# A change to a kernel

A Trainium2 kernel in Tile. Each change is traced through the code before it is run; then its result is given, and at the end why.

## The inputs

From the reference program:

~~~python
D_MODEL = 2048
BATCH = 1
SEQ = 256
DEPTH = 2
N_EVEN = (DEPTH + 1) // 2
N_ODD = DEPTH // 2
DN_ALPHA = (2.0 * DEPTH) ** 0.25
DN_BETA = (8.0 * DEPTH) ** -0.25
LN_EPS = 1e-5
CS_BLOCK = 128
POOL_WIDTH = D_MODEL // 2
POOL_WINDOWS = (2, 4, 8, 16)
POOL_GROUPS = len(POOL_WINDOWS)
POOL_GROUP_DIM = POOL_WIDTH // POOL_GROUPS
SB_HEADS = 8
SB_HEAD_DIM = (D_MODEL - POOL_WIDTH) // SB_HEADS
SB_WIDTH = SB_HEADS * SB_HEAD_DIM
SB_BLOCK = 128
EVEN_IN = POOL_WIDTH + 3 * SB_WIDTH
EVEN_MIX = POOL_WIDTH + SB_WIDTH
SGU_WIDTH = D_MODEL
SGU_GROUPS = 8
SGU_GROUP_DIM = SGU_WIDTH // SGU_GROUPS
SGU_CHUNK = 128
ODD_IN = 2 * SGU_WIDTH
FFN_DIM = 5632
N_EXPERTS = 8
TOP_K = 2
EXPERT_DIM = 1408
kernel_name = 'hybrid_pool_stickbreak_sgu_moe_deepnorm'
_first_inputs = setup_inputs
_narrow_inputs = setup_inputs
~~~

The reference program's inputs, by name, type and shape:

~~~text
x: float32 [1, 256, 2048]
even_w_in: float32 [1, 2048, 4096]
even_pool_w: float32 [1, 4, 256, 256]
even_pool_scale: float32 [1, 1024]
even_w_out: float32 [1, 2048, 2048]
even_ln1_g: float32 [1, 2048]
even_ln1_b: float32 [1, 2048]
even_ffn_w_gu: float32 [1, 2048, 11264]
even_ffn_w_down: float32 [1, 5632, 2048]
even_ln2_g: float32 [1, 2048]
even_ln2_b: float32 [1, 2048]
odd_w_in: float32 [1, 2048, 4096]
odd_sgu_ln_g: float32 [1, 2048]
odd_sgu_ln_b: float32 [1, 2048]
odd_sgu_w: float32 [1, 8, 128, 128]
odd_sgu_b: float32 [1, 8, 128]
odd_w_out: float32 [1, 2048, 2048]
odd_ln1_g: float32 [1, 2048]
odd_ln1_b: float32 [1, 2048]
odd_router: float32 [1, 2048, 8]
odd_moe_w_gu: float32 [1, 8, 2048, 2816]
odd_moe_w_down: float32 [1, 8, 1408, 2048]
odd_ln2_g: float32 [1, 2048]
odd_ln2_b: float32 [1, 2048]
~~~

## The kernel

This version passes the check below.

~~~python
import math
from contextlib import ExitStack
from functools import partial
import numpy as np
import concourse.bass as bass
import concourse.tile as tile
from concourse import mybir
F32 = mybir.dt.float32
F32R = mybir.dt.float32r
BF16 = mybir.dt.bfloat16
I32 = mybir.dt.int32
AF = mybir.ActivationFunctionType
ALU = mybir.AluOpType
AX = mybir.AxisListType
P = 128
D = 2048
KC = D // P
NT = 2
CB = 512
NCB = D // CB
WINDOWS = (2, 4, 8, 16)
NEXP = 8
FF_BLOCKS = 5632 // CB
EXP_W = (512, 512, 384)
EXP_KC = 1408 // P
ALPHA = 4.0 ** 0.25
EPS = 1e-5
PIECE = 4
HALF = 2
RSQRT_MAGIC = float(0x5F3759DF)
C_IDENT = 0
C_LT = 128
C_ONE = 256
C_IOTA1 = 384
C_IOTA8 = 512
C_MAIN = 520
C_NSUF = C_MAIN
C_NONE = C_NSUF + 128
C_NEG = C_NONE + 128
C_BAND = C_NEG + 128
C_ALL = C_BAND + 4 * 384
def make_consts():
    c = np.zeros((P, C_ALL), np.float32)
    i = np.arange(P)
    c[:, C_IDENT:C_IDENT + P] = np.eye(P)
    c[:, C_NSUF:C_NSUF + P] = np.where(i[:, None] >= i[None, :], -1.0, 0.0)
    c[:, C_NONE:C_NONE + P] = -1.0
    c[:, C_NEG:C_NEG + P] = np.where(i[:, None] >= i[None, :], -1e30, 0.0)
    c[:, C_LT:C_LT + P] = i[:, None] < i[None, :]
    c[:, C_ONE:C_ONE + P] = 1.0
    c[:, C_IOTA1:C_IOTA1 + P] = i[None, :] + 1
    c[:, C_IOTA8:C_IOTA8 + NEXP] = np.arange(NEXP)[None, :] - NEXP
    pos = np.arange(2 * P)
    for g, w in enumerate(WINDOWS):
        cnt = np.minimum(pos + 1, w).astype(np.float32)
        s, t = pos[:, None], pos[None, :]
        m = np.where((s <= t) & (s > t - w), np.float32(1.0) / cnt[None, :], np.float32(0.0))
        m = (m - np.eye(2 * P, dtype=np.float32)).astype(np.float32)
        o = C_BAND + g * 384
        c[:, o:o + 256] = m[:P]
        c[:, o + 256:o + 384] = m[P:, P:]
    return c
class Trunk:
    def __init__(self, ctx, tc, i, out):
        self.ctx, self.tc, self.nc, self.i, self.out = ctx, tc, tc.nc, i, out
    def pool(self, name, bufs=1, side=None, space=None):
        kw = {} if space is None else {"space": space}
        return self.tc.tile_pool(name=name, bufs=bufs, side=side, **kw)
    def acc(self):
        return self.pacc.tile([P, CB], F32, tag="acc", name="acc")
    def ps(self):
        return self.pps.tile([P, CB], F32, tag="ps", name="ps")
    def unit(self, name, dt=F32R, shape=None):
        return self.punit.tile(shape or [P, 8, P], dt, tag="unit", name=name)
    def after(self, ins, fence):
        if fence is not None:
            self.tc.add_manual_dep(ins.ins, fence.ins.name, mybir.DependencyInfo(
                mybir.DependencyClass.NoSync, mybir.DependencyReason.DATA), reason="order")
    def load(self, src, w=CB):
        nc = self.nc
        fence = self.plan.pop(0) if self.plan else None
        src = src.rearrange("p (k n) -> p k n", n=w)
        kc = src.shape[1]
        raw = self.praw.tile([P, kc, w], F32, tag="raw", name="raw")
        wh = self.pw.tile([P, kc, w], F32R, tag="wh", name="wh")
        wl = self.pw.tile([P, kc, w], F32R, tag="wl", name="wl")
        nc.sync.dma_start(raw, src)
        nc.scalar.copy(wh, raw)
        self.after(nc.vector.tensor_tensor(wl, raw, wh.bitcast(F32), ALU.subtract), fence)
        return wh, wl, kc
    def loads(self, src, w=CB):
        return [self.load(src[kg], w) for kg in range(src.shape[0])]
    def mm3(self, acc, xh, xl, wh, wl, first, last):
        mm = self.nc.tensor.matmul
        mm(acc, xh, wh, start=first, stop=False)
        mm(acc, xh, wl, start=False, stop=False)
        mm(acc, xl, wh, start=False, stop=last)
    def heads_first(self, groups, lhs, t):
        acc, mm = self.acc(), self.nc.tensor.matmul
        n = sum(g[2] for g in groups)
        k0, late = 0, []
        def remainders():
            for k, wl in late:
                mm(acc, lhs(k, t)[0], wl, start=False, stop=k == n - 1)
            late.clear()
        for wh, wl, kc in groups:
            now = []
            for j in range(kc):
                xh, xl = lhs(k0 + j, t)
                mm(acc, xh, wh[:, j, :], start=k0 + j == 0, stop=False)
                mm(acc, xl, wh[:, j, :], start=False, stop=False)
                now.append((k0 + j, wl[:, j, :]))
            remainders()
            late += now
            k0 += kc
        remainders()
        return acc
    def blocks(self, groups, lhs, tiles, w=CB, between=None, at=8):
        accs = {t: self.acc() for t in tiles}
        n = sum(g[2] for g in groups)
        k0 = 0
        for wh, wl, kc in groups:
            for s in range(0, kc, HALF):
                for t in tiles:
                    for j in range(s, min(s + HALF, kc)):
                        k = k0 + j
                        xh, xl = lhs(k, t)
                        self.mm3(accs[t][:, :w], xh, xl, wh[:, j, :], wl[:, j, :], k == 0, k == n - 1)
                self.step_fill()
                if between is not None and k0 + s + HALF >= at:
                    between()
                    between = None
            k0 += kc
        return accs
    def step_fill(self):
        if self.fill:
            stage = self.fill.pop(0)
            if stage is not None:
                stage()
    def block(self, groups, lhs, t, w=CB, between=None, at=8):
        return self.blocks(groups, lhs, [t], w, between, at)[t]
    def split_evac(self, src, hi, lo):
        self.nc.scalar.copy(hi, src)
        return self.nc.vector.tensor_tensor(lo, src, hi.bitcast(F32), ALU.subtract)
    def transpose4(self, src, n=4):
        ps = self.ps()
        for j in range(n):
            self.nc.tensor.transpose(ps[:, j * P:(j + 1) * P], src[:, j * P:(j + 1) * P], self.ident)
        return ps
    def load_gb(self, g, b):
        res = []
        for v in (g, b):
            cols = []
            for half in range(2):
                r = self.unit("gb", F32, [P, 1024])
                self.nc.sync.dma_start(r, v[half * 1024:(half + 1) * 1024].partition_broadcast(P))
                cols += [r[:, :CB], r[:, CB:]]
            res.append(cols)
        return res
    def stats_tile(self):
        return self.psm.tile([P, NCB, 6], F32, tag="stats", name="stats", bufs=4)
    def rstd(self, stats):
        nc, s = self.nc, self.psm
        mv = s.tile([P, 2], F32, tag="mv", name="mv", bufs=4)
        y = s.tile([P, 1], F32, tag="lny", name="lny", bufs=4)
        nc.vector.bn_aggr(mv, stats)
        v = s.tile([P, 1], F32, tag="lnv", name="lnv", bufs=4)
        w = s.tile([P, 1], F32, tag="lnw", name="lnw", bufs=4)
        q = s.tile([P, 1], F32, tag="lnq", name="lnq", bufs=4)
        nc.vector.tensor_scalar(v, mv[:, 1:2], EPS, None, ALU.add)
        nc.vector.tensor_scalar(y.bitcast(I32), v.bitcast(I32), -0.5, RSQRT_MAGIC, ALU.mult, ALU.add)
        nc.vector.tensor_scalar(w, v, -0.5, None, ALU.mult)
        for _ in range(3):
            nc.vector.scalar_tensor_tensor(q, y, w, y, ALU.mult, ALU.mult)
            self.last = nc.vector.scalar_tensor_tensor(y, q, 1.5, y, ALU.add, ALU.mult)
        return mv[:, 0:1], y
    def nmr(self, mean, rstd):
        r = self.psm.tile([P, 1], F32, tag="nmr", name="nmr", bufs=4)
        self.nc.vector.scalar_tensor_tensor(r, mean, -1.0, rstd, ALU.mult, ALU.mult)
        return r
    def ln_apply(self, x, mean, rstd, G, B, out=None):
        v = self.nc.vector
        out = x if out is None else out
        v.scalar_tensor_tensor(out, x, mean, G, ALU.subtract, ALU.mult)
        v.scalar_tensor_tensor(out, out, rstd, B, ALU.mult, ALU.add)
    def add_stats(self, t, n, acc, stats, first):
        nc = self.nc
        hs = self.h[t][:, n * CB:(n + 1) * CB]
        if first:
            nc.vector.scalar_tensor_tensor(hs, hs, ALPHA, acc, ALU.mult, ALU.add)
        else:
            nc.vector.tensor_tensor(hs, hs, acc, ALU.add)
        if stats is not None:
            nc.vector.bn_stats(stats[:, n, :], hs)
    def ln_to_lhs(self, t, stats, which, xT):
        nc = self.nc
        mean, rstd = self.rstd(stats)
        self.plan += [self.last] * (6 if t else 2)
        nmr = self.nmr(mean, rstd) if t else None
        gc, bc = self.lncols[:, 2 * which, :], self.lncols[:, 2 * which + 1, :]
        for half in range(2):
            xh = self.unit("xh")
            xl = self.unit("xl")
            for q in range(2):
                n = half * 2 + q
                hs = self.h[t][:, n * CB:(n + 1) * CB]
                if t:
                    nc.scalar.activation(hs, hs, AF.Identity, bias=nmr, scale=rstd)
                else:
                    nc.vector.tensor_scalar(hs, hs, mean, rstd, ALU.subtract, ALU.mult)
                ps = self.transpose4(hs).rearrange("p (c t) -> p c t", c=4)
                f = self.pln.tile([P, 4, P], F32, tag="lnT", name="lnT")
                for j in range(4):
                    c = n * 4 + j
                    nc.scalar.activation(f[:, j, :], ps[:, j, :], AF.Identity, bias=bc[:, c:c + 1],
                                         scale=gc[:, c:c + 1])
                self.split_evac(f, xh[:, q * 4:q * 4 + 4, :], xl[:, q * 4:q * 4 + 4, :])
            xT[t, half] = (xh, xl)
    def finish_h(self, G, B):
        v = self.nc.vector
        def piece(t, n, fence):
            hs = self.h[t][:, n * CB:(n + 1) * CB]
            self.after(v.tensor_tensor(hs, hs, G[n], ALU.mult), fence)
            v.tensor_tensor(hs, hs, B[n], ALU.add)
        self.todo = [(t, n, piece) for n in range(NCB) for t in range(NT)]
    def flush(self, fence, k=2):
        for _ in range(min(k, len(self.todo))):
            t, n, piece = self.todo.pop(0)
            piece(t, n, fence)
    @staticmethod
    def lhs_of(xT):
        def lhs(k, t):
            xh, xl = xT[t, k // 8]
            return xh[:, k % 8, :], xl[:, k % 8, :]
        return lhs
    def even_mixer(self):
        nc, i = self.nc, self.i
        xT = {}
        first = []
        def load_x(half, parts):
            raws = {}
            for t in range(NT):
                xT[t, half] = (self.unit("x0h"), self.unit("x0l"))
                raws[t] = self.unit("xraw", F32)
            for k in range(0, 8, 8 // parts):
                yield
                ks = slice(k, k + 8 // parts)
                for t in range(NT):
                    raw = raws[t][:, ks, :]
                    nc.sync.dma_start(raw, i["xT"][t, half].rearrange("p (k n) -> p k n", k=8)[:, ks, :])
                    hi, lo = xT[t, half]
                    self.split_evac(raw, hi[:, ks, :], lo[:, ks, :])
        w0 = i["even_w_in"][0]
        for half in range(2):
            xs = load_x(half, 4 if half == 0 else 2)
            next(xs)
            for k in range(8 * half, 8 * half + 8, 2):
                if half == 0 or k % 4 == 0:
                    next(xs, None)
                o = k % PIECE * CB
                if k == 0:
                    first += [self.load(w0[0, :, j * CB:(j + 1) * CB]) for j in range(2)]
                elif half == 0:
                    first.append(self.load(w0[k // PIECE, :, o:o + 2 * CB]))
                elif o == 0:
                    first.append(self.load(w0[k // PIECE]))
            next(xs, None)
        self.load_consts()
        lhs = self.lhs_of(xT)
        with self.pool("att", side="right") as pa:
            self.pa = pa
            self.ca = pa.tile([P, C_ALL - C_MAIN], F32, tag="ca", name="ca", bufs=1)
            self.band = self.ca[:, C_BAND - C_MAIN:]
            self.nsuf = self.ca[:, 0:P]
            self.none = self.ca[:, P:2 * P]
            self.poolw = pa.tile([P, 4, 2, 256], F32, tag="poolw", name="poolw", bufs=1)
            self.pscale = pa.tile([P, 8], F32, tag="pscale", name="pscale", bufs=1)
            self.negm = pa.tile([P, P], BF16, tag="negm", name="negm", bufs=1)
            self.identb = pa.tile([P, P], BF16, tag="identb", name="identb", bufs=1)
            self.mixA = None
            self.mixP = None
            v = {}
            qk = {}
            for n in range(8):
                groups = first if n == 0 else self.loads(i["even_w_in"][n])
                if n == 2:
                    nc.sync.dma_start(self.ca, i["consts"][:, C_MAIN:C_ALL])
                    nc.vector.tensor_copy(self.negm, self.ca[:, 2 * P:3 * P])
                    nc.vector.tensor_copy(self.identb, self.ident)
                    nc.sync.dma_start(self.poolw, i["even_pool_w"].rearrange("p (g c d) -> p g c d", g=4, c=2))
                    nc.sync.dma_start(self.pscale, i["even_pool_scale"])
                if n == 0:
                    for t in range(NT):
                        v[t] = self.unit("v", F32, [P, 1024])
                if 2 <= n < 6:
                    qk[n] = self.unit("qkT", F32, [P, 4, 2 * P])
                if n >= 6:
                    p = {}
                both = self.blocks(groups, lhs, range(NT)) if n == 0 else None
                for t in range(NT):
                    acc = both[t] if n == 0 else self.block(groups, lhs, t)
                    if n < 2:
                        nc.scalar.copy(v[t][:, n * CB:(n + 1) * CB], acc)
                    elif n < 6:
                        tok = pa.tile([P, CB], F32, tag="tok", name="tok", bufs=2)
                        nc.scalar.mul(tok, acc, 1.0 / math.sqrt(P) if n % 2 == 0 else 1.0)
                        ps = self.transpose4(tok).rearrange("p (c t) -> p c t", c=4)
                        nc.vector.tensor_copy(qk[n][:, :, t * P:(t + 1) * P], ps)
                    else:
                        p[t] = pa.tile([P, CB], F32, tag="p", name="p", bufs=3)
                        nc.scalar.copy(p[t], acc)
                        self.fill += self.pool_mixer(n - 6, t, p)
                if n in (3, 5):
                    self.fill += self.attention((n - 3) // 2, qk[n - 1], qk[n], v)
            while self.fill:
                self.step_fill()
        mixA, mixP = self.mixA, self.mixP
        def mlhs(k, t):
            m = mixA if k < 8 else mixP
            return m[t][0][:, k % 8, :], m[t][1][:, k % 8, :]
        return mlhs
    def attention(self, half, qT, kT, v):
        nc, pa = self.nc, self.pa
        if self.mixA is None:
            self.mixA = {t: (self.unit("mAh"), self.unit("mAl")) for t in range(NT)}
        W = 3 * P
        mm = nc.tensor.matmul
        Zs, As = {}, {}
        def scores(hl):
            Z = Zs[hl] = self.ps()
            mm(Z[:, 0:256], kT[:, hl, 0:P], qT[:, hl, :], start=True, stop=False, skip_group_check=True)
            mm(Z[:, 256:W], kT[:, hl, P:], qT[:, hl, P:], start=False, stop=False, skip_group_check=True)
            mm(Z[:, 0:P], self.identb, self.negm, start=False, stop=False, skip_group_check=True)
            mm(Z[:, 256:W], self.identb, self.negm, start=False, stop=False, skip_group_check=True)
            L = As[hl] = pa.tile([P, W], F32, tag="attL", name="attL", bufs=2)
            nc.scalar.activation(L, Z[:, :W], AF.Abs)
            nc.scalar.activation(L, L, AF.Exp, scale=-1.0)
            nc.scalar.activation(L, L, AF.Ln, bias=1.0)
            nc.vector.scalar_tensor_tensor(L, Z[:, :W], 0.0, L, ALU.max, ALU.add)
        def weights(hl):
            Z, L = Zs[hl], As[hl]
            mm(Z[:, :W], self.nsuf, L, start=False, stop=False, skip_group_check=True)
            mm(Z[:, P:256], self.none, L[:, 256:W], start=False, stop=True, skip_group_check=True)
            a = As[hl] = pa.tile([P, W], F32, tag="atta", name="atta", bufs=2)
            nc.scalar.activation(a, Z[:, :W], AF.Exp)
        def values(hl):
            a = As[hl]
            O = self.ps()
            head = half * 4 + hl
            hs = slice(head * P, (head + 1) * P)
            mm(O[:, 0:256], v[0][:, hs], a[:, 0:256], start=True, stop=False, skip_group_check=True)
            mm(O[:, P:256], v[1][:, hs], a[:, 256:W], start=False, stop=True, skip_group_check=True)
            for t in range(NT):
                hi, lo = self.mixA[t]
                self.split_evac(O[:, t * P:(t + 1) * P], hi[:, head, :], lo[:, head, :])
        S = [None if c == "-" else partial({"s": scores, "w": weights, "v": values}[c[0]], int(c[1])) for c in
             "s0 s1 - w0 w1 v0 s2 v1 s3 - w2 w3 v2 v3".split()]
        return S
    def pool_mixer(self, n, t, p):
        nc, pa = self.nc, self.pa
        mm = nc.tensor.matmul
        if self.mixP is None:
            self.mixP = {}
        dTs = {}
        def means(gl):
            bo = (n * 2 + gl) * 384
            ps = self.ps()
            for c in range(2):
                cs = slice(gl * 256 + c * P, gl * 256 + (c + 1) * P)
                o = ps[:, c * P:(c + 1) * P]
                if t == 0:
                    mm(o, p[0][:, cs], self.band[:, bo:bo + P], start=c == 0, stop=True, skip_group_check=True)
                else:
                    mm(o, p[0][:, cs], self.band[:, bo + P:bo + 256], start=c == 0, stop=False,
                       skip_group_check=True)
                    mm(o, p[1][:, cs], self.band[:, bo + 256:bo + 384], start=False, stop=True,
                       skip_group_check=True)
            dTs[gl] = pa.tile([P, 2, P], F32, tag="dT", name="dT", bufs=2)
            nc.scalar.copy(dTs[gl], ps[:, 0:256].rearrange("p (c t) -> p c t", c=2))
        def project(gl):
            if t not in self.mixP:
                self.mixP[t] = (self.unit("mPh"), self.unit("mPl"))
            hi, lo = self.mixP[t]
            g = n * 2 + gl
            y = self.ps()
            for d in range(2):
                for c in range(2):
                    mm(y[:, d * P:(d + 1) * P], self.poolw[:, g, c, d * P:(d + 1) * P], dTs[gl][:, c, :],
                       start=d == 0 and c == 0, stop=c == 1, skip_group_check=True)
            for d in range(2):
                ch = g * 2 + d
                sc = self.pscale[:, ch:ch + 1]
                ys = y[:, d * P:(d + 1) * P]
                nc.scalar.mul(hi[:, ch, :], ys, sc)
                nc.vector.scalar_tensor_tensor(lo[:, ch, :], ys, sc, hi[:, ch, :].bitcast(F32),
                                               ALU.mult, ALU.subtract)
        return [partial(means, 0), partial(means, 1), partial(project, 0), partial(project, 1)]
    def out_proj(self, w, lhs, g, b, router=None, norm=None):
        stats = [self.stats_tile() for _ in range(NT)]
        for n in range(NCB):
            groups = self.loads(w[n])
            if n == NCB - 1:
                G, B = self.load_gb(g, b)
            for t in range(NT):
                step = None
                if router is not None and n:
                    step = lambda: router(t, n - 1)
                elif norm is not None and t and n == NCB - 1:
                    step = lambda: norm(0, stats[0])
                acc = self.block(groups, lhs, t, between=step)
                self.add_stats(t, n, acc, stats[t], True)
                if router is not None and n == NCB - 1:
                    router(t, n)
        if norm is not None:
            norm(1, stats[1])
        return stats, G, B
    def ffn(self, xT, G, B, norm):
        nc, i = self.nc, self.i
        lhs = self.lhs_of(xT)
        stats = [self.stats_tile() for _ in range(NT)]
        with self.pool("ffn", side="right") as pf:
            def gate_up(j):
                accs = {}
                hT = {}
                for u in range(2):
                    groups = self.loads(i["even_ffn_gu"][j, u])
                    for t in range(NT):
                        accs[u, t] = (self.heads_first if j == u == t == 0 else self.block)(groups, lhs, t)
                        if j == 1 or (j == 0 and u == 1):
                            self.flush(self.lo_ins)
                        if u == 1:
                            hT[t] = self.swiglu(pf, accs[0, t], accs[1, t], CB, 4, "f")
                return hT
            def down(j, hT, last):
                groups = [self.loads(i["even_ffn_down"][j, n]) for n in range(NCB)]
                order = [(t, n) for t in range(NT) for n in range(NCB)] if last else \
                        [(t, n) for n in range(NCB) for t in range(NT)]
                G = B = None
                if last:
                    G, B = self.load_gb(i["even_ln2_g"], i["even_ln2_b"])
                for t, n in order:
                    acc = self.block(groups[n], lambda k, t: (hT[t][0][:, k, :], hT[t][1][:, k, :]), t)
                    self.add_stats(t, n, acc, stats[t] if last else None, j == 0)
                    if last and (t, n) in ((1, 0), (1, NCB - 1)):
                        norm(int(n == NCB - 1), stats[int(n == NCB - 1)])
                return G, B
            prev = None
            self.finish_h(G, B)
            self.lo_ins = None
            for j in range(FF_BLOCKS):
                hT = gate_up(j)
                if prev is not None:
                    down(j - 1, prev, False)
                prev = hT
            G, B = down(FF_BLOCKS - 1, prev, True)
        return G, B
    def swiglu(self, pf, gate, up, w, nch, tag):
        nc = self.nc
        s = self.pln.tile([P, CB], F32, tag="lnT", name="silu")
        nc.scalar.activation(s[:, :w], gate[:, :w], AF.Silu)
        nc.vector.tensor_tensor(s[:, :w], s[:, :w], up[:, :w], ALU.mult)
        ps = self.transpose4(s, nch)
        hi = pf.tile([P, 4, P], F32R, tag="hTh", name="hTh", bufs=4 if tag == "f" else 3)
        lo = pf.tile([P, 4, P], F32R, tag="hTl", name="hTl", bufs=4 if tag == "f" else 3)
        pv = ps[:, :w].rearrange("p (c t) -> p c t", c=nch)
        self.lo_ins = self.split_evac(pv, hi[:, :nch, :], lo[:, :nch, :])
        return hi, lo
    def sgu(self, xT, G0, B0):
        nc, i = self.nc, self.i
        lhs = self.lhs_of(xT)
        mix = {}
        with self.pool("sgu", side="right") as pg:
            wT = pg.tile([P, 8, P], F32, tag="sguw", name="sguw", bufs=1)
            bB = self.unit("sgub", F32)
            v = {(t, hf): pg.tile([P, 1024], F32, tag="sguv", name="sguv", bufs=4)
                 for t in range(NT) for hf in range(2)}
            mT = {}
            self.finish_h(G0, B0)
            stats = [self.stats_tile() for _ in range(NT)]
            G = B = None
            for n in range(8):
                groups = self.loads(i["odd_w_in"][n])
                if n == 1:
                    nc.sync.dma_start(wT, i["odd_sgu_w"].rearrange("p (g t) -> p g t", g=8))
                    nc.sync.dma_start(bB.rearrange("p g t -> p (g t)"), i["odd_sgu_b"].partition_broadcast(P))
                    nc.gpsimd.affine_select(wT, wT, pattern=[[0, 8], [1, P]], compare_op=ALU.is_ge, fill=0.0,
                                            base=0, channel_multiplier=-1)
                if n == 3:
                    G, B = self.load_gb(i["odd_sgu_ln_g"], i["odd_sgu_ln_b"])
                for t in range(NT):
                    acc = (self.heads_first if n == t == 0 else self.block)(groups, lhs, t)
                    if n < 4:
                        vs = v[t, n // 2][:, (n % 2) * CB:(n % 2 + 1) * CB]
                        nc.scalar.activation(vs, acc, AF.Gelu_apprx_tanh)
                        bs = nc.vector.bn_stats(stats[t][:, n, :], vs)
                        if n in (1, 2):
                            self.flush(bs)
                        if n == 3:
                            mean, rstd = self.rstd(stats[t])
                            for q in range(4):
                                vs = v[t, q // 2][:, (q % 2) * CB:(q % 2 + 1) * CB]
                                self.ln_apply(vs, mean, rstd, G[q], B[q])
                                ps = self.ps()
                                for j in range(4):
                                    c = q * 4 + j
                                    nc.tensor.matmul(ps[:, j * P:(j + 1) * P],
                                                     v[t, q // 2][:, (c % 8) * P:(c % 8 + 1) * P],
                                                     wT[:, c // 2, :], start=True, stop=True)
                                if q % 2 == 0:
                                    mT[t, q // 2] = self.unit("mT", F32)
                                nc.vector.tensor_tensor(
                                    mT[t, q // 2][:, (q % 2) * 4:(q % 2) * 4 + 4, :].rearrange(
                                        "p (g c) t -> p g c t", c=2),
                                    ps.rearrange("p (g c t) -> p g c t", g=2, c=2),
                                    bB[:, q * 2:q * 2 + 2, :].unsqueeze(2).to_broadcast([P, 2, 2, P]),
                                    ALU.add)
                    else:
                        q = n - 4
                        u = pg.tile([P, CB], F32, tag="sguu", name="sguu", bufs=1)
                        nc.scalar.activation(u, acc, AF.Gelu_apprx_tanh)
                        ps = self.transpose4(u).rearrange("p (c t) -> p c t", c=4)
                        m = self.pln.tile([P, 4, P], F32, tag="lnT", name="sgum")
                        cs = slice((q % 2) * 4, (q % 2) * 4 + 4)
                        nc.vector.tensor_tensor(m, ps, mT[t, q // 2][:, cs, :], ALU.mult)
                        if q % 2 == 0:
                            mix[t, q // 2] = (self.unit("mxh"), self.unit("mxl"))
                        hi, lo = mix[t, q // 2]
                        self.split_evac(m, hi[:, cs, :], lo[:, cs, :])
        return self.lhs_of(mix)
    def router_prep(self, pm):
        nc, i = self.nc, self.i
        self.gR = pm.tile([P, 2, P], F32, tag="Dt", name="gR", bufs=2)[:, 0, :].rearrange("p (k e) -> p k e", k=KC)
        tmp = self.pln.tile([P, KC * (NEXP + 2)], F32, tag="lnT", name="bR")
        bR = tmp[:, :KC * NEXP].rearrange("p (k e) -> p k e", k=KC)
        cols = tmp[:, KC * NEXP:].rearrange("p (a c) -> p a c", a=2)
        red = pm.tile([P, 2 * NEXP], F32, tag="rred", name="rred", bufs=1)
        self.rows = pm.tile([P, 2 * NEXP], F32, tag="rrows", name="rrows", bufs=1)
        nc.sync.dma_start(bR, i["odd_router"].rearrange("p (k e) -> p k e", k=KC))
        nc.sync.dma_start(cols, i["ln_cols"][:, 4 * KC:].rearrange("p (a c) -> p a c", a=2))
        for a, dst in ((0, self.gR), (1, bR)):
            nc.vector.tensor_tensor(dst, bR, cols[:, a, :].unsqueeze(2).to_broadcast([P, KC, NEXP]), ALU.mult)
            nc.vector.tensor_reduce(red[:, a * NEXP:(a + 1) * NEXP], dst.rearrange("p k e -> p e k"), AX.X, ALU.add)
        ps = self.ps()
        nc.tensor.matmul(ps[:, :2 * NEXP], self.c[:, C_ONE:C_ONE + P], red, start=True, stop=True)
        nc.vector.tensor_copy(self.rows, ps[:, :2 * NEXP])
        self.lg = [self.acc() for _ in range(NT)]
        nc.scalar.preload_act_table_set("natural_log_exp_and_others")
    def router_step(self, t, n):
        nc = self.nc
        ps = self.transpose4(self.h[t][:, n * CB:(n + 1) * CB])
        rT = self.pln.tile([P, CB], F32, tag="lnT", name="rT")
        nc.scalar.copy(rT, ps)
        for j in range(4):
            k = n * 4 + j
            nc.tensor.matmul(self.lg[t][:, :NEXP], rT[:, j * P:(j + 1) * P], self.gR[:, k, :],
                             start=k == 0, stop=k == KC - 1)
    def token_parts(self, src, dst, q, fence):
        cs = slice(q * CB, (q + 1) * CB)
        self.nc.scalar.copy(dst[0][:, cs], src)
        self.after(self.nc.vector.tensor_tensor(dst[1][:, cs], src, dst[0][:, cs].bitcast(F32), ALU.subtract), fence)
    def moe(self, pm, stats, G, B):
        nc, tc, i = self.nc, self.tc, self.i
        xtok = {}
        sel, pos1, gg = {}, {}, {}
        gall = pm.tile([P, 3, P], F32R, tag="gg", name="gg", bufs=1)
        nc.vector.tensor_copy(gall[:, 0, :], self.ident)
        nc.gpsimd.memset(gall[:, 1:, :].bitcast(F32), 0.0)
        mm = nc.tensor.matmul
        for t in range(NT):
            gg[t] = gall[:, 0:t + 2:t + 1, :]
        for t in range(NT):
            for half in range(2):
                xtok[t, half] = (self.unit("xth", shape=[P, 1024]), self.unit("xtl", shape=[P, 1024]))
        gates = {}
        for t in range(NT):
            mean, rstd = self.rstd(stats[t])
            if t == 0:
                self.plan += [self.last]
            nmr = self.nmr(mean, rstd)
            hs = [self.h[t][:, n * CB:(n + 1) * CB] for n in range(NCB)]
            if t:
                for n in range(NCB):
                    nc.scalar.activation(hs[n], hs[n], AF.Identity, bias=nmr, scale=rstd)
            lrow = pm.tile([P, NEXP], F32, tag="lrow", name="lrow", bufs=1)
            logits = pm.tile([P, NEXP], F32, tag="logits", name="logits", bufs=1)
            nc.vector.scalar_tensor_tensor(lrow, self.rows[:, :NEXP], nmr, self.rows[:, NEXP:],
                                           ALU.mult, ALU.add)
            nc.vector.scalar_tensor_tensor(logits, self.lg[t][:, :NEXP], rstd, lrow, ALU.mult, ALU.add)
            sel[t], gates[t] = self.top2(logits)
            if t == 0:
                for n in range(NCB):
                    self.ln_apply(hs[n], mean, rstd, G[n], B[n])
                h0 = hs
        fence = self.last
        self.plan += [fence] * 3
        self.keep_busy(8, self.c[:, :CB // 2].bitcast(BF16))
        self.after(nc.vector.tensor_tensor(hs[0], hs[0], G[0], ALU.mult), fence)
        self.after(nc.vector.tensor_tensor(hs[0], hs[0], B[0], ALU.add), fence)
        for t in range(NT):
            pp = self.ps()
            if t == 1:
                mm(pp[:, :NEXP], self.c[:, C_ONE:C_ONE + P], sel[0], start=True, stop=False)
            mm(pp[:, :NEXP], self.c[:, C_LT:C_LT + P], sel[t], start=t == 0, stop=True)
            pos1[t] = pm.tile([P, NEXP], F32, tag="pos1", name="pos1", bufs=2)
            ins = nc.vector.scalar_tensor_tensor(pos1[t], pp[:, :NEXP], 1.0, sel[t], ALU.add, ALU.mult)
            self.after(ins, fence)
        self.keep_busy(6, self.c[:, :CB // 2].bitcast(BF16))
        gat = self.gather(xtok, [pos1[t][:, 0:2] for t in range(NT)], gg, 0, 0)
        fence = self.last
        for n in range(NCB):
            if n:
                self.after(nc.vector.tensor_tensor(hs[n], hs[n], G[n], ALU.mult), fence)
                self.after(nc.vector.tensor_tensor(hs[n], hs[n], B[n], ALU.add), fence)
            self.token_parts(h0[n], xtok[0, n // 2], n % 2, fence)
            self.token_parts(hs[n], xtok[1, n // 2], n % 2, fence)
        for t in range(NT):
            gv = gg[t][:, 1, :2 * NEXP].rearrange("p (e s) -> p e s", s=2)
            nc.scalar.copy(gv[:, :, 0], gates[t])
            nc.vector.tensor_tensor(gv[:, :, 1], gates[t], gv[:, :, 0].bitcast(F32), ALU.subtract)
        cnt = self.ps()
        mm(cnt[:, :NEXP], self.c[:, C_ONE:C_ONE + P], sel[0], start=True, stop=False)
        mm(cnt[:, :NEXP], self.c[:, C_ONE:C_ONE + P], sel[1], start=False, stop=True)
        most = pm.tile([P, 1], I32, tag="most", name="most", bufs=1)
        nc.vector.tensor_reduce(most, cnt[:, :NEXP], AX.X, ALU.max)
        fstats = [self.stats_tile() for _ in range(NT)]
        for q in range(4):
            gat[3](q)
        gat[4]()
        for e in range(NEXP):
            cur = gat
            hT = self.expert_up(e, cur, e % 2)
            step = None
            if e % 2 and e + 1 < NEXP:
                gat = self.gather(xtok, [pos1[t][:, e + 1:e + 3] for t in range(NT)], gg, e + 1, 0)
                gat[4]()
                step = gat[3]
            self.expert_down(e, cur, e % 2, hT, e == 0, fstats if e == NEXP - 1 else None, step)
        G, B = self.load_gb(i["odd_ln2_g"], i["odd_ln2_b"])
        self.final_norm(fstats, G, B, self.ends)
        for t in range(NT):
            nc.scalar.copy(self.h[t][:, D - CB:], self.ends[t])
        most_v = nc.values_load(most[0:1, 0:1], min_val=0, max_val=2 * P)
        with tc.If(most_v > P):
            pr = pm.tile([P, NT, NEXP], F32, tag="pr", name="pr", bufs=1)
            for t in range(NT):
                nc.vector.tensor_copy(pr[:, t, :], pos1[t])
            with tc.For_i(0, NEXP) as e:
                gat = self.gather(xtok, [pr[:, t, 0:1] for t in range(NT)], gg, 0, P, num=1)
                gat[4]()
                for q in range(4):
                    gat[3](q)
                hT = self.expert_up(e, gat, 0)
                self.expert_down(e, gat, 0, hT, False, None)
                sh = self.pln.tile([P, NT, 3 * NEXP], F32, tag="lnT", name="sh")
                for t in range(NT):
                    gv = gg[t][:, 1, :2 * NEXP]
                    nc.vector.tensor_copy(sh[:, t, :NEXP], pr[:, t, :])
                    nc.vector.tensor_copy(sh[:, t, NEXP:], gv.bitcast(F32))
                    nc.vector.tensor_copy(pr[:, t, 0:NEXP - 1], sh[:, t, 1:NEXP])
                    nc.vector.tensor_copy(gv[:, 0:2 * NEXP - 2], sh[:, t, NEXP + 2:3 * NEXP])
            for t in range(NT):
                for n in range(NCB):
                    nc.vector.bn_stats(fstats[t][:, n, :], self.h[t][:, n * CB:(n + 1) * CB])
            self.final_norm(fstats, G, B)
    def final_norm(self, stats, G, B, ends=None):
        nc = self.nc
        mm, v = nc.tensor.matmul, nc.vector
        src = {(t, n): self.h[t][:, n * CB:(n + 1) * CB] for t in range(NT) for n in range(NCB)}
        if ends is not None:
            for t in range(NT):
                src[t, NCB - 1] = ends[t]
        own = [(0, 1), (0, 2), (1, 1)]
        rest = [(0, 3), (1, 2), (1, 3)]
        accs = {}
        for k in own:
            accs[k] = self.acc()
            mm(accs[k], self.ident, B[k[1]], start=True, stop=False)
        o2 = [self.pw.tile([P, NCB, CB], F32, tag="wh", name="o") for _ in range(NT)]
        o = {(t, n): o2[t][:, n, :] for t in range(NT) for n in range(NCB)}
        ms = [self.rstd(stats[t]) for t in range(NT)]
        nmr = [self.nmr(*m) for m in ms]
        def store(t, n):
            nc.sync.dma_start(self.out[t * P:(t + 1) * P, n * CB:(n + 1) * CB], o[t, n])
        for t in range(NT):
            self.ln_apply(src[t, 0], *ms[t], G[0], B[0], o[t, 0])
            store(t, 0)
        for t, n in own + rest:
            nc.scalar.activation(o[t, n], src[t, n], AF.Identity, bias=nmr[t], scale=ms[t][1])
            v.tensor_tensor(o[t, n], o[t, n], G[n], ALU.mult)
            if (t, n) in own:
                mm(accs[t, n], self.ident, o[t, n], start=False, stop=True)
        for t, n in rest:
            v.tensor_tensor(o[t, n], o[t, n], B[n], ALU.add)
        for k in range(3):
            nc.scalar.copy(o[own[k]], accs[own[k]])
            store(*own[k])
            store(*rest[k])
    def top2(self, logits):
        nc, s = self.nc, self.pm
        vec = nc.vector
        def small(tag, w=NEXP, bufs=2):
            return s.tile([P, w], F32, tag=tag, name=tag, bufs=bufs)
        m8 = small("m8", bufs=1)
        vec.max(m8, logits)
        i8 = self.c[:, C_IOTA8:C_IOTA8 + NEXP]
        eq, idx, ohs = [], [], []
        for r in range(2):
            eq.append(small(f"eq{r}", bufs=1))
            idx.append(small(f"idx{r}", 1, bufs=1))
            ohs.append(small(f"oh{r}", bufs=1))
            vec.scalar_tensor_tensor(eq[r], logits, m8[:, r:r + 1], i8, ALU.is_equal, ALU.mult)
            if r:
                vec.scalar_tensor_tensor(eq[r], ohs[0], 0.0, eq[r], ALU.is_equal, ALU.mult)
            vec.tensor_reduce(idx[r], eq[r], AX.X, ALU.min)
            if r:
                sel = small("sel")
                self.last = vec.scalar_tensor_tensor(sel, i8, idx[1], ohs[0], ALU.is_equal, ALU.add)
            vec.tensor_scalar(ohs[r], i8, idx[r], None, ALU.is_equal)
        ex = small("ex", 1, bufs=1)
        w1 = small("w1", 1, bufs=1)
        w2 = small("w2", 1, bufs=1)
        vec.tensor_tensor(ex, m8[:, 1:2], m8[:, 0:1], ALU.subtract)
        nc.scalar.activation(ex, ex, AF.Exp)
        vec.tensor_scalar(w1, ex, 1.0, None, ALU.add)
        vec.reciprocal(w1, w1)
        vec.tensor_tensor(w2, ex, w1, ALU.mult)
        gates = small("gates")
        vec.tensor_scalar(gates, ohs[0], w1, None, ALU.mult)
        vec.scalar_tensor_tensor(gates, ohs[1], w2, gates, ALU.mult, ALU.add)
        return sel, gates
    def gather(self, xtok, pos, gg, e, offset, num=2):
        nc, pm = self.nc, self.pm
        mm = nc.tensor.matmul
        Dt = []
        for t in range(NT):
            d = pm.tile([P, 2, P], F32R, tag="Dt", name="Dt", bufs=2)[:, :num, :]
            for p in range(num):
                if offset:
                    nc.vector.tensor_scalar(d[:, p, :], self.iota1, float(offset), pos[t][:, p:p + 1],
                                            ALU.add, ALU.is_equal)
                else:
                    self.last = nc.vector.tensor_scalar(d[:, p, :], self.iota1, pos[t][:, p:p + 1], None,
                                                        ALU.is_equal)
            Dt.append(d)
        xe = {}
        us = {}
        def quarter(q):
            for part in range(2):
                if q % (3 - num) == 0:
                    us[part] = self.unit("xe", shape=[P, (3 - num) * 4, num * P])
                u = us[part][:, q % (3 - num) * 4:q % (3 - num) * 4 + 4, :]
                for r in range(2):
                    ps = self.ps()
                    for j in range(2):
                        o = ps[:, j * num * P:(j + 1) * num * P]
                        c = q * 4 + r * 2 + j
                        cs = slice((c % 8) * P, (c % 8 + 1) * P)
                        for t in range(NT):
                            mm(o, xtok[t, c // 8][part][:, cs], Dt[t].rearrange("p a b -> p (a b)"),
                               start=j == 0 and t == 0, stop=t == 1, skip_group_check=True)
                    nc.scalar.copy(u[:, r * 2:r * 2 + 2, :],
                                   ps[:, :2 * num * P].rearrange("p (c t) -> p c t", c=2))
                xe[q, part] = u
        DTs, gss = [], []
        def slots():
            for p in range(num):
                ps = self.ps()
                for t in range(NT):
                    mm(ps[:, t * 256:(t + 1) * 256], Dt[t][:, p, :], gg[t], start=t == 0, stop=True,
                       skip_group_check=True)
                DT = pm.tile([P, NT, P], F32R, tag="DT", name="DT", bufs=3)
                pv = ps.rearrange("p (a b) -> p a b", a=2)
                nc.scalar.copy(DT, pv[:, :, 0:P])
                gs = pm.tile([P, 1], F32, tag="gs", name="gs", bufs=4)
                nc.vector.tensor_reduce(gs, pv[:, :, P + 2 * (e + p):P + 2 * (e + p) + 2], AX.XY, ALU.add)
                DTs.append(DT)
                gss.append(gs)
        return xe, DTs, gss, quarter, slots
    def expert_up(self, e, gat, p):
        i, pm = self.i, self.pm
        xe = gat[0]
        def lhs(k, t):
            ts = slice(p * P, (p + 1) * P)
            return xe[k // 4, 0][:, k % 4, ts], xe[k // 4, 1][:, k % 4, ts]
        hT = []
        for b, w in enumerate(EXP_W):
            accs = []
            for u in range(2):
                groups = self.loads(i["odd_moe_gu"][e, b * 2 + u] if b < 2 else i["odd_moe_gu2"][e, u], w)
                accs.append(self.block(groups, lhs, 0, w))
            hT.append(self.swiglu(pm, accs[0], accs[1], w, w // P, "m"))
        return hT
    def expert_down(self, e, gat, p, hT, first, stats, step=None):
        nc, i, pm = self.nc, self.i, self.pm
        DT, gs = gat[1][p], gat[2][p]
        def lhs(k, t):
            return hT[k // 4][0][:, k % 4, :], hT[k // 4][1][:, k % 4, :]
        for n in range(NCB):
            if step is not None:
                step(n)
            groups = []
            for k in range(0, EXP_KC, PIECE):
                o, kc = k * CB * P, min(PIECE, EXP_KC - k)
                src = i["odd_moe_down"][e, n][o:o + kc * CB * P].rearrange("(p m) -> p m", p=P)
                groups.append(self.load(src))
            acc = self.block(groups, lhs, 0)
            yh = pm.tile([P, CB], F32R, tag="yh", name="yh", bufs=1)
            yl = pm.tile([P, CB], F32R, tag="yl", name="yl", bufs=1)
            nc.scalar.mul(yh, acc, gs)
            nc.vector.scalar_tensor_tensor(yl, acc, gs, yh.bitcast(F32), ALU.mult, ALU.subtract)
            whole = stats is not None and n == NCB - 1
            pss = [self.ps() for _ in range(NT)]
            if whole:
                for t in range(NT):
                    nc.tensor.matmul(pss[t], self.ident, self.h[t][:, n * CB:], start=True, stop=False)
            for t in range(NT):
                ps = pss[t]
                nc.tensor.matmul(ps, DT[:, t, :], yh, start=not whole, stop=False)
                nc.tensor.matmul(ps, DT[:, t, :], yl, start=False, stop=True)
                if whole:
                    nc.vector.bn_stats(stats[t][:, n, :], ps)
                else:
                    self.add_stats(t, n, ps, None if stats is None else stats[t], first)
            if whole:
                self.ends = pss
    def load_consts(self):
        nc, i = self.nc, self.i
        nc.sync.dma_start(self.c, i["consts"][:, 0:C_MAIN])
        nc.sync.dma_start(self.lncols, i["ln_cols"][:, :4 * KC].rearrange("p (a c) -> p a c", a=4))
    def keep_busy(self, n, src):
        ps = self.ps()
        for _ in range(n):
            self.nc.tensor.matmul(ps, src[:, :P], src, start=True, stop=True)
    def build(self):
        nc, ctx, i = self.nc, self.ctx, self.i
        e = ctx.enter_context
        pc = e(self.pool("const"))
        self.psm = e(self.pool("small"))
        self.pln = e(self.pool("ln", 2))
        self.praw = e(self.pool("raw", 5))
        self.pw = e(self.pool("w", 4))
        self.punit = e(self.pool("units", 17))
        self.pacc = e(self.pool("acc", 4, space=bass.MemoryType.PSUM))
        self.pps = e(self.pool("ps", 4, space=bass.MemoryType.PSUM))
        self.c = pc.tile([P, C_MAIN], F32, tag="c", name="c")
        self.plan = []
        self.fill = []
        self.lncols = pc.tile([P, 4, KC], F32, tag="lncols", name="lncols")
        self.ident = self.c[:, C_IDENT:C_IDENT + P]
        self.iota1 = self.c[:, C_IOTA1:C_IOTA1 + P]
        nc.scalar.preload_act_table_set("natural_log_exp_and_others")
        zeros = self.unit("zeros", BF16, [P, CB])
        nc.vector.memset(zeros, 0.0)
        self.keep_busy(10, zeros)
        mlhs = self.even_mixer()
        ph = e(self.pool("h", side="right"))
        self.h = [ph.tile([P, D], F32, tag=f"h{t}", name=f"h{t}") for t in range(NT)]
        for t in range(NT):
            nc.sync.dma_start(self.h[t], i["x"][t * P:(t + 1) * P, :])
        xT, yT = {}, {}
        _, G, B = self.out_proj(i["even_w_out"], mlhs, i["even_ln1_g"], i["even_ln1_b"],
                                norm=lambda t, stats: self.ln_to_lhs(t, stats, 0, xT))
        G, B = self.ffn(xT, G, B, lambda t, stats: self.ln_to_lhs(t, stats, 1, yT))
        mlhs = self.sgu(yT, G, B)
        pm = e(self.pool("moe", side="right"))
        self.pm = pm
        self.router_prep(pm)
        stats, G, B = self.out_proj(i["odd_w_out"], mlhs, i["odd_ln1_g"], i["odd_ln1_b"], self.router_step)
        self.moe(pm, stats, G, B)
def trunk_kernel(tc, i, out):
    with ExitStack() as ctx:
        Trunk(ctx, tc, i, out).build()
def pack_cols(w, cols, width):
    n = w.shape[0] // (P * PIECE)
    v = np.stack([w[:, c:c + width] for c in cols])
    v = v.reshape(len(cols), n, PIECE, P, width)
    return np.ascontiguousarray(v.transpose(0, 1, 3, 2, 4)).reshape(len(cols), n, P, PIECE * width)
def layouts(x, even_w_in, even_pool_w, even_pool_scale, even_w_out, even_ln1_g, even_ln1_b,
            even_ffn_w_gu, even_ffn_w_down, even_ln2_g, even_ln2_b,
            odd_w_in, odd_sgu_ln_g, odd_sgu_ln_b, odd_sgu_w, odd_sgu_b, odd_w_out,
            odd_ln1_g, odd_ln1_b, odd_router, odd_moe_w_gu, odd_moe_w_down,
            odd_ln2_g, odd_ln2_b):
    a = {}
    x2 = np.ascontiguousarray(x[0])
    a["x"] = x2
    a["xT"] = np.ascontiguousarray(
        x2.reshape(NT, P, 2, 8, P).transpose(0, 2, 4, 3, 1)).reshape(NT, 2, P, 8 * P)
    a["consts"] = make_consts()
    cols = [3072, 3584, 1024, 2048, 1536, 2560, 0, 512]
    a["even_w_in"] = pack_cols(even_w_in[0], cols, CB)
    a["even_pool_w"] = np.ascontiguousarray(
        even_pool_w[0].reshape(4, 2, P, 256).transpose(2, 0, 1, 3)).reshape(P, 4 * 2 * 256)
    a["even_pool_scale"] = np.ascontiguousarray(even_pool_scale[0].reshape(8, P).T)
    wo = pack_cols(even_w_out[0], range(0, D, CB), CB)
    a["even_w_out"] = np.ascontiguousarray(np.roll(wo, wo.shape[1] // 2, axis=1))
    for n, v in (("even_ln1_g", even_ln1_g), ("even_ln1_b", even_ln1_b), ("even_ln2_g", even_ln2_g),
                 ("even_ln2_b", even_ln2_b), ("odd_ln1_g", odd_ln1_g), ("odd_ln1_b", odd_ln1_b),
                 ("odd_ln2_g", odd_ln2_g), ("odd_ln2_b", odd_ln2_b),
                 ("odd_sgu_ln_g", odd_sgu_ln_g), ("odd_sgu_ln_b", odd_sgu_ln_b)):
        a[n] = np.ascontiguousarray(v[0])
    ff = FF_BLOCKS * CB
    cols = [c for j in range(FF_BLOCKS) for c in (j * CB, ff + j * CB)]
    a["even_ffn_gu"] = pack_cols(even_ffn_w_gu[0], cols, CB).reshape(FF_BLOCKS, 2, KC // PIECE, P, PIECE * CB)
    wd = even_ffn_w_down[0].reshape(FF_BLOCKS, 4 // PIECE, PIECE, P, NCB, CB)
    a["even_ffn_down"] = np.ascontiguousarray(wd.transpose(0, 4, 1, 3, 2, 5)).reshape(
        FF_BLOCKS, NCB, 4 // PIECE, P, PIECE * CB)
    a["odd_w_in"] = pack_cols(odd_w_in[0], [2048, 2560, 3072, 3584, 0, 512, 1024, 1536], CB)
    a["ln_cols"] = np.ascontiguousarray(np.stack(
        [v[0].reshape(KC, P).T for v in (even_ln1_g, even_ln1_b, even_ln2_g, even_ln2_b, odd_ln1_g, odd_ln1_b)],
        axis=1)).reshape(P, 6 * KC)
    a["odd_sgu_w"] = np.ascontiguousarray(odd_sgu_w[0].transpose(2, 0, 1)).reshape(P, 8 * P)
    a["odd_sgu_b"] = np.ascontiguousarray(odd_sgu_b[0].reshape(8 * P))
    a["odd_w_out"] = pack_cols(odd_w_out[0], range(0, D, CB), CB)
    a["odd_router"] = np.ascontiguousarray(
        odd_router[0].reshape(KC, P, NEXP).transpose(1, 0, 2)).reshape(P, KC * NEXP)
    ed = EXP_KC * P
    gu = odd_moe_w_gu[0]
    a["odd_moe_gu"] = np.stack([pack_cols(gu[x], [0, ed, CB, ed + CB], CB) for x in range(NEXP)])
    a["odd_moe_gu2"] = np.stack([pack_cols(gu[x], [2 * CB, ed + 2 * CB], EXP_W[2]) for x in range(NEXP)])
    wd = odd_moe_w_down[0].reshape(NEXP, EXP_KC, P, NCB, CB)
    a["odd_moe_down"] = np.concatenate(
        [np.ascontiguousarray(wd[:, k:k + kc].transpose(0, 3, 2, 1, 4)).reshape(NEXP, NCB, P * kc * CB)
         for k, kc in ((k, min(PIECE, EXP_KC - k)) for k in range(0, EXP_KC, PIECE))], axis=2)
    return a
def build_nc(shapes):
    import concourse.bacc as bacc
    nc = bacc.Bacc("TRN2", target_bir_lowering=False, num_devices=1, dynamic_dma_scratch_size=1024)
    i = {n: nc.dram_tensor(f"in_{n}_dram", s, F32, kind="ExternalInput").ap() for n, s in shapes.items()}
    out = nc.dram_tensor("out_0_dram", (NT * P, D), F32, kind="ExternalOutput").ap()
    with tile.TileContext(nc) as tc:
        trunk_kernel(tc, i, out)
    return nc
def kernel(**inputs):
    from concourse.bass_utils import run_bass_kernel_spmd as run
    a = layouts(**{n: np.asarray(v) for n, v in inputs.items()})
    nc = build_nc({n: v.shape for n, v in a.items()})
    r = run(nc, [{f"in_{n}_dram": v for n, v in a.items()}], core_ids=[0])
    return r.results[0]["out_0_dram"].reshape(1, NT * P, D)
~~~

## The check

Each version is built for the chip and then run in the instruction-level simulator with its race detector on. The run must end, and the outputs must be finite and agree with the reference within bounds. A version can fail by a data race, a semaphore race, a deadlock, NaN or inf, wrong values, a read of memory that it has not written, or a refusal by the build. The simulator fills memory that was never written with NaN and refuses most reads of bytes that still belong to an earlier tile. Tile gives a tile its slot at its first write; tiles of one tag take their slots in the order in which the code first writes them, while other ready work may be reordered; a deadlock over slots is found when the kernel is built.

## Change 1, to the kernel above

~~~diff
--- before.py
+++ after.py
@@ -637,8 +637,6 @@
             self.expert_down(e, cur, e % 2, hT, e == 0, fstats if e == NEXP - 1 else None, step)
         G, B = self.load_gb(i["odd_ln2_g"], i["odd_ln2_b"])
         self.final_norm(fstats, G, B, self.ends)
-        for t in range(NT):
-            nc.scalar.copy(self.h[t][:, D - CB:], self.ends[t])
         most_v = nc.values_load(most[0:1, 0:1], min_val=0, max_val=2 * P)
         with tc.If(most_v > P):
             pr = pm.tile([P, NT, NEXP], F32, tag="pr", name="pr", bufs=1)
@@ -692,9 +690,12 @@
         for t, n in rest:
             v.tensor_tensor(o[t, n], o[t, n], B[n], ALU.add)
         for k in range(3):
-            nc.scalar.copy(o[own[k]], accs[own[k]])
+            last = nc.scalar.copy(o[own[k]], accs[own[k]])
             store(*own[k])
             store(*rest[k])
+        if ends is not None:
+            for t in range(NT):
+                self.after(nc.scalar.copy(self.h[t][:, D - CB:], ends[t]), last)
     def top2(self, logits):
         nc, s = self.nc, self.pm
         vec = nc.vector
@@ -808,21 +809,26 @@
             yl = pm.tile([P, CB], F32R, tag="yl", name="yl", bufs=1)
             nc.scalar.mul(yh, acc, gs)
             nc.vector.scalar_tensor_tensor(yl, acc, gs, yh.bitcast(F32), ALU.mult, ALU.subtract)
-            whole = stats is not None and n == NCB - 1
-            pss = [self.ps() for _ in range(NT)]
-            if whole:
-                for t in range(NT):
-                    nc.tensor.matmul(pss[t], self.ident, self.h[t][:, n * CB:], start=True, stop=False)
+            if stats is not None and n == NCB - 1:
+                self.ends = self.scatter_whole(DT, yh, yl, n, stats)
+                break
             for t in range(NT):
-                ps = pss[t]
-                nc.tensor.matmul(ps, DT[:, t, :], yh, start=not whole, stop=False)
+                ps = self.ps()
+                nc.tensor.matmul(ps, DT[:, t, :], yh, start=True, stop=False)
                 nc.tensor.matmul(ps, DT[:, t, :], yl, start=False, stop=True)
-                if whole:
-                    nc.vector.bn_stats(stats[t][:, n, :], ps)
-                else:
-                    self.add_stats(t, n, ps, None if stats is None else stats[t], first)
-            if whole:
-                self.ends = pss
+                self.add_stats(t, n, ps, None if stats is None else stats[t], first)
+    def scatter_whole(self, DT, yh, yl, n, stats):
+        mm, v = self.nc.tensor.matmul, self.nc.vector
+        hs = [self.h[t][:, n * CB:(n + 1) * CB] for t in range(NT)]
+        ps = [self.ps() for _ in range(NT)]
+        mm(ps[0], self.ident, hs[0], start=True, stop=False)
+        mm(ps[0], DT[:, 0, :], yh, start=False, stop=False)
+        mm(ps[1], DT[:, 1, :], yh, start=True, stop=False)
+        mm(ps[1], self.ident, hs[1], start=False, stop=False)
+        for t in range(NT):
+            mm(ps[t], DT[:, t, :], yl, start=False, stop=True)
+            v.bn_stats(stats[t][:, n, :], ps[t])
+        return ps
     def load_consts(self):
         nc, i = self.nc, self.i
         nc.sync.dma_start(self.c, i["consts"][:, 0:C_MAIN])
~~~

### Trace

1. The diff, hunk by hunk.
- Hunk 1, `moe`: removes the two `nc.scalar.copy(self.h[t][:, D - CB:], self.ends[t])` after `final_norm`. Touches `h0`, `h1` columns 1536:2048 and two PSUM tiles of tag "ps".
- Hunk 2, `final_norm`: names the evacuation copy `last`, and adds the same two copies under `if ends is not None`, each with a NoSync edge through `self.after(..., last)`.
- Hunk 3, `expert_down`: drops `whole` and `pss`, calls `scatter_whole` and breaks when `stats is not None and n == NCB - 1`, and otherwise allocates `ps` inside the `t` loop.
- Hunk 3, new `scatter_whole`: two "ps" tiles of [128, 512] fp32, six matmuls in a new order, two `bn_stats` into `stats[t][:, 3, :]`.

2. The ordinary path of `expert_down`. Trips e = 0, n = 0..3: `stats` is None, so each t takes `ps = self.ps()`, then `start=True` with `yh`, `start=False, stop=True` with `yl`, then `add_stats(t, n, ps, None, True)`. Before the change `start=not whole` gave True on these trips. Trip e = 3, n = 1: `step(1)` runs the gather quarter, then the same two matmuls, with `first` False. Trip e = 7, n = 0..2: `stats` is `fstats`, n is not 3, so `add_stats` adds and writes `stats[t][:, n, :]`.
Does moving `self.ps()` into the loop alter slot order? A slot is given at the first write. The first writes were t = 0 then t = 1 before, and they are t = 0 then t = 1 now. The instruction stream on these trips is the same.

3. The `break`. It fires only at e = 7, n = 3. `range(NCB)` ends at 3, so no trip is lost. `step` for e = 7 is None, because `e + 1 < NEXP` is 8 < 8, false. Nothing follows the loop in `expert_down`. In the `For_i` body the call is `expert_down(e, gat, 0, hT, False, None)`, so `scatter_whole` is never reached there.

4. Operands in `scatter_whole`. `hs[t]` is `self.h[t][:, 1536:2048]`, the range the old `n * CB:` slice gave, since D = 2048. It is [128, 512] fp32 in SBUF, last written by `add_stats` of expert 6. `self.ident` is [128, 128] fp32. `DT[:, t, :]` is [128, 128] F32R, paired with F32R `yh` and `yl`. Each output is 512 fp32 columns, one 2 KiB bank, on 128 partitions. The four pairings (ident with h, DT with yh, DT with yl, `bn_stats` on PSUM) are those of the old branch. `bn_stats` has one PSUM input, on VectorE.

5. Accumulation flags, by bank. TensorE order:
- ps[0]: ident·hs[0], start=True. Clears the bits of bank A on four quadrants, writes all 512 columns, sets the bits.
- ps[0]: DT0·yh, adds.
- ps[1]: DT1·yh, start=True.
- ps[1]: ident·hs[1], adds.
- ps[0]: DT0·yl, adds, stop. ps[1]: DT1·yl, adds, stop.

Does the `start=True` on ps[1] wipe the open group in ps[0]? The Trainium skill, "PSUM — Partial Sum Buffer", states that a first matmul clears the written-bits only in the 2 KiB bank that holds its output. ps[0] and ps[1] are two live tiles of tag "ps", each a full bank, from `self.pool("ps", 4, space=bass.MemoryType.PSUM)`. Bank A keeps its bits, so the `yl` term adds to h + DT0·yh.

Does each bank see its start first? The Trainium skill, "TensorE: Matmul & The Clock Gate", states that matmuls start and end in program order. The `start=True` matmul is also the first write of each tile, and later writes to the same tile depend on it. Each group has one start and one stop, and the stop comes last.

6. The new order on ps[1]. The group now opens with an F32R matmul and continues with an fp32 one. Does the opener cover the whole bank? `DT[:, 1, :]` has 128 columns, so M = 128 and all four quadrants are written; `yh` supplies 512 columns. Every element is overwritten and its bit set, so no stale or NaN byte is added. The fp32 matmul with `start=False` then accumulates, a form that `final_norm` also issues as `mm(accs[t, n], self.ident, o[t, n], start=False, stop=True)`. The result is DT1·yh + h + DT1·yl in place of h + DT1·yh + DT1·yl, a difference of fp32 rounding order only. These sums feed `bn_stats` and the output, not the router, which ran earlier.

7. Slots of tag "ps", 4 buffers. Before the pair come the tiles of n = 1 and n = 2. ps[0] takes the slot four tiles back, (n = 1, t = 0), and ps[1] takes that of (n = 1, t = 1). Both are freed by `add_stats`, which waits on nothing from n = 3. The first write of ps[1] now needs `yh` of n = 3. `yh` has `bufs=1` and needs the n = 2 matmuls done, which lie earlier on TensorE. First-write order remains ps[0], ps[1]. No cycle forms. In PSUM `final_norm` takes only `self.acc()` tiles, three of four, so holding two "ps" slots blocks nothing before the `If`.

8. The moved copies. Removed with hunk 1: a read of `ends[t]` and a write of `h[t][:, 1536:]`, which the `If` body depends on. Hunk 2 issues both at the end of `final_norm`, and the old lines stood directly after that call, so the position in traced order is the same. `self.ends` is set in `expert_down`, to what `scatter_whole` returns, before `self.final_norm(fstats, G, B, self.ends)`. Is `last` bound? The loop `for k in range(3)` always runs, leaving the copy of `accs[(1, 1)]`.

Does the direction of the edge make a cycle? `after` is called as `after(new instruction, fence)`, with `last` traced earlier, and both are ScalarE instructions. `last` depends on the closing matmul of (1, 1), the multiply by G[1] and the activation on `h1[:, 512:1024]`. None of these reads `h[t][:, 1536:]`, and `src[t, NCB - 1] = ends[t]` redirects block 3 to PSUM. So `last` never waits on the moved copies.

Neighbours on ScalarE: the activations on `ends[0]` and `ends[1]` for `rest`, then the three evacuations, then the moved copies. VectorE reads the same banks in `bn_stats`, which `rstd` and hence those activations follow; Tile serializes two engines on one bank. The write to `h[t][:, 1536:]` follows its TensorE read in `scatter_whole` through the dependence on `ends[t]`.

9. The second call, `self.final_norm(fstats, G, B)` inside the `If`, has `ends` None. No copy and no manual edge are added there. Its reads of `h[t][:, 1536:]` see the bytes the moved copies wrote before the block.

10. Weighing. No step found a fault certain on any schedule, nor a possible one from the printed lines. The riskiest new access is `mm(ps[1], self.ident, hs[1], start=False, stop=False)`; it is closed by `mm(ps[1], DT[:, 1, :], yh, start=True, stop=False)`, which writes the whole of its own bank first. The manual edge points backward in traced order on one engine. The version should build, run to the end and agree with the reference.

Verdict before the run: it passes the check (chance of passing: 93 in 100).

### Result

The version passed the check. It also gave the right result on a Trainium2 chip.

## Why change 1 passed

A near version deadlocked:

~~~text
DeadlockException: Deadlock detected!
Tile ps_15304 (needed by I-15288, BassTileLoopBlock from kernel.py::647) is waiting for a slot of tag 'ps' (without tag= or offset=, a tile's tag is its name) of pool 'ps' (bufs=4); only 2 of that tag's slots are held (by ps_15175, ps_15176), but this control-flow block can't start until as many are free as its body uses.
If the tiles on a line above must be live at the same time, raise bufs= for their tag or give some of them another tag.
  line 941, in kernel: nc = build_nc({n: v.shape for n, v in a.items()})
  line 935, in build_nc: with tile.TileContext(nc) as tc:
~~~

From that version to this one:

~~~diff
--- before.py
+++ after.py
@@ -640,6 +640,4 @@
         most_v = nc.values_load(most[0:1, 0:1], min_val=0, max_val=2 * P)
         with tc.If(most_v > P):
-            for t in range(NT):
-                nc.scalar.copy(self.h[t][:, D - CB:], self.ends[t])
             pr = pm.tile([P, NT, NEXP], F32, tag="pr", name="pr", bufs=1)
             for t in range(NT):
@@ -693,7 +691,10 @@
             v.tensor_tensor(o[t, n], o[t, n], B[n], ALU.add)
         for k in range(3):
-            nc.scalar.copy(o[own[k]], accs[own[k]])
+            last = nc.scalar.copy(o[own[k]], accs[own[k]])
             store(*own[k])
             store(*rest[k])
+        if ends is not None:
+            for t in range(NT):
+                self.after(nc.scalar.copy(self.h[t][:, D - CB:], ends[t]), last)
     def top2(self, logits):
         nc, s = self.nc, self.pm
~~~

The change holds because the two PSUM tiles in `self.ends` are last read before the conditional block. `scatter_whole` returns two tiles of tag "ps", and the pool has 4 buffers. Their final readers are the copies under `if ends is not None:` at the end of `final_norm`, traced before `with tc.If(most_v > P)`. All four slots are then free for the `For_i` body.

The near version put `nc.scalar.copy(self.h[t][:, D - CB:], self.ends[t])` inside the `If`. Its message gives the rule: a control-flow block cannot start until as many slots of a tag are free as its body uses. It reports two held, by ps_15175 and ps_15176, which match the two `ends` tiles, the only "ps" tiles from outside that the `If` reads, while ps_15304 waits for a slot for the loop block I-15288. Tile found this while building, so nothing reached a chip. The original kernel was protected the same way, with the copies directly after `final_norm`.

The edge `self.after(..., last)` points to an earlier ScalarE copy that reads nothing the moved copies write. In `scatter_whole` each tile has its own bank and opens with `start=True` over 128 partitions and 512 columns. By the Trainium skill, "PSUM — Partial Sum Buffer", that clears the written-bits of that bank only. The chip run gave the right result.

The trace in hindsight. Step 8 decided it: the moved copies keep their traced position, outside the `If`, and `last` does not depend on them. Steps 5 and 6 closed the flag order.

Step 9 is false in one detail: `add_stats` in the `For_i` body rewrites `h[t][:, 1536:]` on every trip, so the second `final_norm` reads those sums, which start from the bytes of the moved copies. The verdict does not depend on it.

Step 7 closed slot pressure only up to the `If`, and step 9 looked only at data inside it. The trace never stated that the block needs the two held "ps" slots released, which is the rule in the near version's message. Step 8 rested on the direction of the edge in `add_manual_dep`, whose code is not printed; the completed build and run show only that the edge closes no cycle. The chip result settles the F32R opener followed by an fp32 accumulate on `ps[1]`.

To carry over. When moving the last reader of a pooled PSUM tile near a `tc.If` or `tc.For_i`, check whether it lands inside the block. If it does, count the slots of that tag still held at entry against what the body uses.
